# A change to a kernel

A Trainium2 kernel in raw Bass. Each change is traced through the code before it is run; then its result is given, and at the end why.

## The inputs

From the reference program:

~~~python
D_MODEL = 1024
BATCH = 1
SEQ = 1024
DEPTH = 1
N_Q_HEADS = 8
N_KV_HEADS = 2
HEAD_DIM = 64
Q_GROUP = N_Q_HEADS // N_KV_HEADS
ATTN_WIDTH = N_Q_HEADS * HEAD_DIM
KV_WIDTH = N_KV_HEADS * HEAD_DIM
WINDOW = 128
BLOCK = 128
N_BUCKETS = 32
MAX_DISTANCE = 128
NEG_INF = -1e30
SSM_WIDTH = D_MODEL // 2
SSM_GROUP = 16
SSM_GROUPS = SSM_WIDTH // SSM_GROUP
SSM_STATE = 64
DT_MIN = 1e-3
DT_MAX = 1e-1
N_BRANCHES = 2
D_FF = 4 * D_MODEL
IN_WIDTH = ATTN_WIDTH + 2 * KV_WIDTH + SSM_WIDTH + N_BRANCHES * D_MODEL
SPLITS = (ATTN_WIDTH, ATTN_WIDTH + KV_WIDTH, ATTN_WIDTH + 2 * KV_WIDTH,
          ATTN_WIDTH + 2 * KV_WIDTH + SSM_WIDTH, ATTN_WIDTH + 2 * KV_WIDTH + SSM_WIDTH + D_MODEL)
RMS_EPS = 1e-6
CHUNK = 128
A_GROUPS = 8
A_WIDTH = 512
A_HEAD = A_WIDTH // A_GROUPS
B_WIDTH = 512
CONV_WIDTH = 3
C_WIDTH = 512
POOL_WINDOWS = (2, 4, 8, 16)
C_GROUP = C_WIDTH // len(POOL_WINDOWS)
IN_TOTAL = 3 * A_WIDTH + 4 * B_WIDTH + 2 * C_WIDTH + 3 * D_MODEL
LN_EPS = 1e-5
def setup_inputs(seed=0):
    out = dict(first_inputs(seed))
    for name, value in second_inputs(seed + 1).items():
        if name != "x":
            out[name + "_2"] = value
    return out
def setup_inputs(seed=0):
    import zlib
    import numpy as np
    out = dict(_drawn_inputs(seed))
    spreads = {}
    factors = {'sinks': 6.553, 'lam_re': 8.0}
    for name, (base, spread) in spreads.items():
        noise = np.random.default_rng([zlib.crc32(name.encode()), seed]).standard_normal(out[name].shape)
        drawn = base * np.exp(spread * noise) if base else spread * noise
        out[name] = __import__('jax').numpy.asarray(drawn.astype(out[name].dtype))
    for name, factor in factors.items():
        out[name] = (out[name] * factor).astype(out[name].dtype)
    return out
~~~

## The kernel

This version passes the check below. Parts that the changes do not touch are left out, as marked.

~~~python
import concourse.bass as bass
from concourse import mybir
from contextlib import ExitStack
import numpy as np
P = 128
SEQ, D = 1024, 1024
KD = D // P
MT = SEQ // P
HALF = SEQ // 2
HEADS, KV, HD = 8, 2, 64
BUCKETS, WINDOW, MAXD = 32, 128, 128
G, C, NS = 32, 16, 64
# ... lines 13 to 19 left out
CONV = 3
POOLS = (2, 4, 8, 16)
RMS_EPS, LN_EPS = 1e-6, 1e-5
NEG = -1e30
ROWLEN = 3 * P
A_U, A_V, A_Z, B_X, B_B, B_C, B_Z, C_X, C_Z, G_A, G_B, G_C = [0, 512, 1024, 1536, 2048, 2560, 3072, 3584, 4096,
# ... lines 26 to 28 left out
def pair(name, n, dmas=1):
    for i in range(0, n, 2):
        PANELS.append(([(name, i), (name, i + 1)], dmas))
# ... lines 32 to 38 stand in the diff
pair("at", 8, 2)
pair("gl", 4)
# ... lines 41 to 43 left out
SEVEN = [("f", i, 0) for i in range(2, 14)]
# ... lines 45 to 69 left out
MERGE_ORDER = "bca"
# ... lines 71 to 76 stand in the diff
for _p, (_keys, _d) in enumerate(PANELS):
    SLOT.append(len(_slots) % 2)
    if _d:
        _slots.append(_p)
    _sum[SLOT[_p]] += 16 * _d
# ... lines 82 to 88 stand in the diff
for _i in range(2):
    _order.remove(("wo", _i))
# ... lines 91 to 93 left out
UNIT = {key: n for n, key in enumerate(_order)}
LAST_OF = [max(UNIT[key] for key in keys) + 1 for keys, d in PANELS]
# ... lines 96 to 103 stand in the diff
    FILLS += [(("g", 2 * _u), "A0a"), (("pt", _u), "A1")]
# ... lines 105 to 125 left out
OUT_OPENS = (0, 1, 6)
CHUNKS = 4
def out_fills(j, ms=range(4)):
# ... lines 129 to 170 left out
    j, c, what = load
# ... lines 172 to 174 left out
    if (j, what) in ((0, (0, 0)), (2, (1, 1))):
# ... lines 176 to 199 left out
for _key, _buf in FILLS:
    TURN[_key] = COUNT.get(_buf, 0)
# ... lines 202 to 208 stand in the diff
RSTD_ORDER += [("w3", m) for m in range(MT)]
RSTD = {key: n + 1 for n, key in enumerate(RSTD_ORDER)}
def bucket_rows():
    rows = np.zeros((BUCKETS + 1, ROWLEN), np.float32)
    half = BUCKETS // 2
# ... lines 214 to 223 left out
def hybrid_kernel(nc, io, out):
# ... lines 225 to 228 left out
    with ctx:
        arena = ctx.enter_context(nc.sbuf_tensor("arena", [P, 207 * 256], f32))
        ORIGIN = nc.sbuf_base - 207 * KB
        def at(name, shape, kib, dt=f32):
            return nc.alloc_sbuf_tensor_at(name, shape, dt, offset=ORIGIN + int(kib * KB))
        def sem(name):
            return ctx.enter_context(nc.semaphore(name))
        def dram(name, shape):
            return nc.dram_tensor(name, shape, f32, kind="Internal").ap()
        raw = at("raw", [P, 2, KD, 2 * P], 0)
        rawk = at("rawk", [P, 2, KW, W4], 0)
        WH, WL = at("WH", [P, 2, KD, P], 16, f32r), at("WL", [P, 2, KD, P], 24, f32r)
        vec = at("vec", [P, 256], 32)
        KZ = at("KZ", [P, 2 * P], 33, f32r)
# ... lines 243 to 250 stand in the diff
        VC = at("VC", [P, MT, KV, 2, HD], 140.5, f32r)
        vtmp = at("vtmp", [P, SEQ], 156.5)
        ust = [at("ust0", [P, SEQ], 168.5), at("ust1", [P, SEQ], 160.5)]
        bsel, rel = at("bsel", [BUCKETS + 1, ROWLEN], 160.5), at("rel", [BUCKETS + 1, HEADS], 162)
        brow = at("brow", [HEADS, ROWLEN], 162.5)
# ... lines 256 to 329 left out
        M = at("M", [P, KD, SEQ], 66.5)
# ... lines 331 to 344 left out
        def column(n, at_=[0]):
            at_[0] += n
            return vec[:, at_[0] - n:at_[0]]
        cw, cb, psc, sink = column(CONV * KW), column(KW), column(KW), column(HEADS)
        mx, nm, den, es, rd = [column(8) for _ in range(5)]
        ss0, fr0, ssA, frA, ssB, frB, ssC0, ssC1, frC, ssD, frD, ssE, frE = [column(MT) for _ in range(13)]
# ... lines 351 to 356 stand in the diff
               "X0": ctx.enter_context(nc.psum_tensor("X0", [P, 1024], f32)),
               "X1": ctx.enter_context(nc.psum_tensor("X1", [P, 1024], f32))}
        def psum(key):
            b = BUF[key]
            if len(b) == 2:
                return acc[b][:]
            h = "ab".index(b[2])
            return acc[b[:2]][:, HALF * h:HALF * (h + 1)]
# ... lines 365 to 370 left out
        w_in_s = [sem("w_loaded0"), sem("w_loaded1")]
        w_hi, w_lo, tile_done = sem("w_hi"), sem("w_lo"), sem("tile_done")
        evicted = {b: sem("evicted_" + b) for b in COUNT}
        dchain, pchain, achain = sem("dve_chain"), sem("pool_chain"), sem("act_chain")
        x_in = [sem(f"x{m}_loaded") for m in range(MT)]
# ... lines 376 to 382 stand in the diff
        u_out, u_in = [sem("u_stored0"), sem("u_stored1")], [sem("u_loaded0"), sem("u_loaded1")]
# ... lines 384 to 401 left out
        hs_ready, out_hi, out_lo = sem("hidden_squared"), sem("out_split_hi"), sem("out_split_lo")
        a_sum, w_sum, step_done = sem("hidden_sum"), sem("out_weights_sum"), sem("out_step")
        rows2_in, sqC, x2_made = sem("rows2_loaded"), sem("f_squared"), sem("x2_made")
        x2_out = [sem(f"x2_{m}_stored") for m in range(MT)]
        sqD, xn2 = sem("x2_squared"), sem("x2_normed")
        block2_in, ws_in = sem("block2_loaded"), sem("ws_loaded")
# ... lines 408 to 418 left out
        stored = [sem(f"stored{i}") for i in range(3)]
# ... lines 420 to 425 stand in the diff
        def filled(eng, key):
            eng.wait_ge(tile_done, DONE[key])
        def freed(eng, key):
            eng.wait_ge(evicted[BUF[key]], TURN[key] + 1)
# ... lines 430 to 433 left out
        def in_time(t):
# ... lines 435 to 446 stand in the diff
        def seven_weights(p, j):
            quarter = raw[:, SLOT[PANEL_OF["P", p, 0][0]]]
# ... lines 449 to 461 left out
        def last_weights(p, j):
            first, second = M[:, :, 2 * P * p:2 * P * p + P], M[:, :, 2 * P * p + P:2 * P * (p + 1)]
# ... lines 464 to 494 left out
        def load_home(load):
            j, c, what = load
# ... lines 497 to 510 left out
        def step_past(eng, s):
            j, c = STEPS[s]
            if c == CHUNKS - 1:
# ... lines 514 to 519 stand in the diff
            return slice(P * (m % 4), P * (m % 4 + 1))
        @block.sync
        def _(sp):
            state = [0]
            def panel_free(key):
                p = PANEL_AT[key]
                assert p == state[0]
                state[0] += 1
                if p in PANEL_PAST:
                    sp.wait_ge(w_lo, LAST_OF[PANEL_PAST[p]])
                return SLOT[p]
            def panel(key, src):
                s = panel_free(key)
                dst = raw[:, s, 0:DEPTH_K.get(key[0], KD), :]
                sp.dma_start(dst, src).then_inc(w_in_s[s], 16)
# ... lines 535 to 549 stand in the diff
                    for n, name in enumerate(("lam_re", "lam_im")):
# ... lines 551 to 678 left out
            sp.dma_start(post1[:], bass.AP(io["norm_mix_post"].tensor, 0, [[0, P], [1, D]])).then_inc(rows1_in, 16)
            sp.dma_start(pre2[:], bass.AP(io["norm_mlp_pre"].tensor, 0, [[0, P], [1, D]])).then_inc(rows1_in, 16)
# ... lines 681 to 687 left out
            for m in range(2, MT):
# ... lines 689 to 693 left out
                sp.dma_start(xr1[m % 3][:], xv[:, m, :]).then_inc(xr1_in[m % 3], 16)
                if m == 3:
                    fi_panel(2)
            def seven_panel(p, w, col):
# ... lines 698 to 704 stand in the diff
                else:
                    sp.dma_start(a_scr[0, i], S[:, HALF:SEQ]).then_inc(x1_out[T % 3], 16)
# ... lines 707 to 709 left out
            def out_load(load):
                j, c, what = load
# ... lines 712 to 765 left out
            sp.dma_start(post2[:], bass.AP(io["norm_mlp_post"].tensor, 0, [[0, P], [1, D]])).then_inc(rows2_in, 16)
# ... lines 767 to 920 left out
        def _(act):
            state = [0]
# ... lines 923 to 932 left out
            def hi(key):
                assert UNIT[key] == state[0], key
                state[0] += 1
                p, i = PANEL_OF[key]
                if p in HOME:
# ... lines 938 to 954 stand in the diff
                        src = V2WR[:] if key[0] == "v2w" else WOR[:, :, 256 * i:256 * (i + 1)] if key[0] == "wo" else PLR[:]
                    A(whole_home(key), src, ACT.Copy).then_inc(w_hi, 1)
# ... lines 957 to 960 left out
            def seven_hi(p, j):
# ... lines 962 to 966 left out
                if j in (0, 3, 6):
                    act.wait_ge(w_in_s[SLOT[PANEL_OF[key][0]]], LOADED[PANEL_OF[key][0]])
# ... lines 969 to 1019 stand in the diff
            act.dma_start(b_scr, brow[:].rearrange("h (o m) -> h o m", o=1).to_broadcast([HEADS, P, ROWLEN])
                          ).then_inc(b_out, 16)
# ... lines 1022 to 1028 stand in the diff
            A(lam[:, 12, :], lam[:, 10, :], ACT.Sin).then_inc(trig_ready, 1)
            A(lam[:, 13, :], lam[:, 11, :], ACT.Sin).then_inc(trig_ready, 1)
            hi(("u", 0))
            filled(act, ("kv", 0))
            for g in range(KV):
                hp = slice(g * HD, (g + 1) * HD)
                A(KC[g][hp], psum(("kv", 0))[hp], ACT.Copy).then_inc(k_hi, 1)
            hi(("u", 1))
            filled(act, ("kv", 1))
            A(vtmp[:], psum(("kv", 1)), ACT.Copy).then_inc(evicted["A1"], 1)
# ... lines 1039 to 1252 left out
            def pooled_high(t):
# ... lines 1254 to 1256 left out
                A(PH[:], Y[:, t, :], ACT.Copy).then_inc(branch_hi, 1)
            def pooled_scale(t):
                filled(act, ("pl", t, 1))
                if t == 0:
                    act.wait_ge(vec_in, 48)
                for h in range(2):
                    A(Y[:, t, HALF * h:HALF * (h + 1)], psum(("pl", t, h)), ACT.Copy, scale=psc[:, t:t + 1]
                      ).then_inc(evicted[BUF["pl", t, h]], 1)
            def b_high(t):
                act.wait_ge(b_product, 4)
                A(BVH[t // 2][:, t % 2, :], Y[:, t, :], ACT.Copy).then_inc(branch_hi, 1)
# ... lines 1268 to 1489 left out
        def _(dve):
# ... lines 1491 to 1498 left out
            def link(ins):
                after(mark(ins))
# ... lines 1501 to 1509 left out
            def lo(key):
                assert UNIT[key] == state[0], key
                state[0] += 1
                p, i = PANEL_OF[key]
# ... lines 1514 to 1521 stand in the diff
                    if p in HOME:
                        src = V2WR[:] if key[0] == "v2w" else WOR[:, :, 256 * i:256 * (i + 1)] if key[0] == "wo" else PLR[:]
                    TT(low, src, high.bitcast(f32), ALU.subtract).then_inc(w_lo, 1)
            def seven_lo(p, j):
# ... lines 1526 to 1528 left out
                dve.wait_ge(w_hi, UNIT[key] + 1)
                TT(seven_home(WL, p, j), seven_weights(p, j), seven_home(WH, p, j).bitcast(f32), ALU.subtract).then_inc(w_lo, 1)
            def seven_sums(p, ns):
# ... lines 1532 to 1535 left out
                if ns[0] == 0:
                    dve.wait_ge(w_in_s[SLOT[panel]], LOADED[panel])
# ... lines 1538 to 1543 left out
            def follow(key):
                r = RING[key] + 1
                if r < len(RING_KEYS) and UNIT[RING_KEYS[r]] == state[0]:
# ... lines 1547 to 1590 stand in the diff
            lo(("kv", 1))
# ... lines 1592 to 1594 left out
            for b in range(4):
                for g2 in range(2):
# ... lines 1597 to 1600 left out
                    nc.vector.tensor_copy(Cr[pp, 4 * b:4 * b + 4, :], re).then_inc(evicted["X0"] if final else c_ready, 1)
# ... lines 1602 to 1788 left out
            def seven_dve(p, j):
# ... lines 1790 to 1830 left out
                if kind == "b" and n in (1, 2):
                    freed(dve, key)
                    X, G = Y[:, 2 * i + h, cols], CG[h][:, cols]
# ... lines 1834 to 1877 left out
            def hidden_square(T):
# ... lines 1879 to 1885 left out
                S = stage[T % 3][:]
                TT(S, S, S, ALU.mult).then_inc(hs_ready, 1)
            def hidden_sum(q, n):
# ... lines 1889 to 1899 stand in the diff
                                        (1, S[:, 0], E[:, second], ALU.subtract), (3, O[:, second], S[:, 1], ALU.subtract))[n]
                TT(S[:, dst], left, right, op).then_inc(a_sum, 1)
# ... lines 1902 to 2065 left out
            for s in range(2, len(STEPS)):
# ... lines 2067 to 2074 left out
                if s == STEP[4, 1]:
                    for m in range(4):
# ... lines 2077 to 2083 stand in the diff
                if 1 <= r < 5:
# ... lines 2085 to 2160 left out
            def a_space(t):
# ... lines 2162 to 2167 left out
                for h in range(2):
                    S = psum(("sg", t, h))
                    link(STT(S.rearrange("p (n t) -> p n t", n=KW), S.rearrange("p (n t) -> p n t", n=KW), lng[:, t:t + 1],
                             bsb[:, t:t + 1, :].to_broadcast([P, KW, P]), ALU.mult, ALU.add))
                    X = Y[:, t, HALF * h:HALF * (h + 1)]
                    TT(X, X, S, ALU.mult).then_inc(evicted[BUF["sg", t, h]], 1)
            dve.wait_ge(vec_in, 48)
            seven_run(1)
            def w3_sum(n):
                q = [[w3_quarter(W3R, k, h) for h in range(2)] for k in range(2)]
                for i in ((0, 1), (3,), (), (2,))[n]:
# ... lines 2179 to 2188 left out
            def w3_low(n):
                src, low, high = W3_SPLIT[n]
# ... lines 2191 to 2217 left out
            def merge(s, f):
# ... lines 2219 to 2224 left out
                G = M[:, f, :] if s == "b" else (GC if s == "c" else GA)[f][:]
# ... lines 2226 to 2279 left out
        def _(pe):
            mm = nc.tensor.matmul
            state = [0]
            def begin(key):
                if TURN[key]:
                    pe.wait_ge(evicted[BUF[key]], TURN[key])
            def end(ins, *keys):
                for key in keys:
                    assert FILLS[state[0]][0] == key, (FILLS[state[0]], key)
                    state[0] += 1
                ins.then_inc(tile_done, len(keys))
# ... lines 2291 to 2304 left out
            def half_passes(key, x, h, low, late):
                r, kb, dst = RING[key] % 2, DEPTH_K.get(key[0], KD), psum(key)[:, HALF * h:HALF * (h + 1)]
                for k in range(kb):
                    mm(dst, WH[:, r, k, :], x(k, h)[0], start=(k == 0), stop=False)
                low()
                for k in range(kb):
                    mm(dst, WL[:, r, k, :], x(k, h)[0], start=False, stop=False)
                late()
                for k in range(kb):
                    last = mm(dst, WH[:, r, k, :], x(k, h)[1], start=False, stop=(k == kb - 1))
                return last
            def half_tile(key, x, h, ks=None):
                kb, dst = DEPTH_K.get(key[0], KD), psum(key)
                if dst.shape[1] > HALF:
                    dst = dst[:, HALF * h:HALF * (h + 1)]
                for k in ks or range(kb):
                    last = product(dst, key, x, k, h)
                return last
            def tile(key, x, each=None):
                begin(key)
                pe.wait_ge(w_lo, UNIT[key] + 1)
                for k in range(DEPTH_K.get(key[0], KD)):
                    if each:
                        each(k)
                    for h in range(2):
                        last = product(psum(key)[:, HALF * h:HALF * (h + 1)], key, x, k, h)
                end(last, key)
            def two_tiles(first, second, x, each, late=1):
                kb = DEPTH_K.get(first[0], KD)
                for ks in (range(kb - late), range(kb - late, kb)):
                    for key in (first, second):
                        if ks[0] == 0:
                            begin(key)
                            pe.wait_ge(w_lo, UNIT[key] + 1)
# ... lines 2339 to 2344 left out
            def turn_tokens(key, src):
                begin(key)
# ... lines 2347 to 2403 stand in the diff
                for t in range(4):
# ... lines 2405 to 2521 left out
            tile(("at", 0), ao)
            tile(("at", 1), ao)
            pe.wait_ge(u_in[1], 16)
            chunk_inputs(1)
            tile(("at", 2), ao)
            tile(("at", 3), ao)
# ... lines 2528 to 2532 left out
            tile(("at", 4), ao)
# ... lines 2534 to 2538 left out
                tile(("at", f), ao)
# ... lines 2540 to 2561 left out
                return token_tile(psum(("wo", m))[:, W4 * n:W4 * (n + 1)], xb_tokens, lambda k: WOH[n][:, k, :],
                                  lambda k: WOL[n][:, k, :], m,
                                  (lambda k: pe.wait_ge(ml_ready, k + 1)) if m == 0 and n == 0 else None, ks=ks)
# ... lines 2565 to 2588 left out
            def token_lows():
                for m in (6, 7):
                    freed(pe, ("t1", m))
# ... lines 2592 to 2684 left out
            def v2_tile(m, ks=range(KD)):
# ... lines 2686 to 2688 left out
                if m == 0:
                    for k in ks:
                        if k == KW:
                            pe.wait_ge(w_lo, UNIT["v2w", 1] + 1)
# ... lines 2693 to 2700 left out
            t2_turn(6)
# ... lines 2702 to 2708 stand in the diff
            end(last, ("ws", 0))
# ... lines 2710 to 2715 left out
            last.then_inc(v2_front, 1)
# ... lines 2717 to 2766 left out
        def _(pool):
            TT, TS = nc.gpsimd.tensor_tensor, nc.gpsimd.tensor_scalar
            chain = [0]
            def link(ins):
                chain[0] += 1
                ins.then_inc(pchain, 1)
                pool.wait_ge(pchain, chain[0])
            made = [0]
# ... lines 2775 to 2778 left out
            def rstd(key, dst, src, eps=RMS_EPS):
                made[0] += 1
                assert RSTD[key] == made[0]
                link(TS(dst, src, eps, None, ALU.add))
# ... lines 2783 to 2791 stand in the diff
            FR, FI, NRR, RHO, MINUS = (lam[:, n, :] for n in (16, 17, 18, 19, 20))
# ... lines 2793 to 2862 left out
            link(TT(RHO, RHO, RHO, ALU.mult))
# ... lines 2864 to 2869 stand in the diff
            while m < CH:
# ... lines 2871 to 2934 left out
            for m in range(MT):
# ... lines 2936 to 2938 left out
                pool.wait_ge(rstd_made, made[0])
                TT(col(lnm, m), col(lnm, m), col(lnr, m), ALU.mult).then_inc(ln_mid, 1)
            for t in range(MT):
                pool.wait_ge(sqE, 4 * (t // 2) + 3 + t % 2)
                link(TS(col(frE, t), col(ssE, t), col(ssD, t), RMS_EPS, ALU.add, ALU.add))
# ... lines 2944 to 2950 stand in the diff
def shape_constants():
# ... lines 2952 to 2962 stand in the diff
    out = nc.dram_tensor("out", (1, SEQ, D), mybir.dt.float32, kind="ExternalOutput").ap()
# ... lines 2964 to 2966 left out
~~~

## The check

Each version is built for the chip and then run in the instruction-level simulator with its race detector on. The run must end, and the outputs must be finite and agree with the reference within bounds. A version can fail by a data race, a semaphore race, a deadlock, NaN or inf, wrong values, a read of memory that it has not written, or a refusal by the build. The simulator fills memory that was never written with NaN and refuses most reads of bytes that still belong to an earlier tile.

## Change 1, to the kernel above

~~~diff
--- before.py
+++ after.py
@@ -32,7 +32,7 @@
 def single(name, n):
     for i in range(n):
         PANELS.append(([(name, i)], 1))
-pair("q", 4, 2)
+pair("q", 4)
 pair("kv", 2)
 pair("u", 4)
 pair("g", 32)
@@ -71,6 +71,7 @@
 for _n in MERGE_ORDER:
     pair(_n + "p", 8)
 WHOLE = ("wo", "v2w", "plw", "P")
+OWN_HOME = (("q", 2), ("q", 3))
 DEPTH_K = {"at": KW, "gl": KW, "sb": KW, "ap": KW, "bp": KW, "cp": KW}
 UNIT, PANEL_OF, LAST_OF, LOADED, RING, RING_KEYS = {}, {}, [], [], {}, []
 _sum, SLOT, _slots = [0, 0], [], []
@@ -82,7 +83,7 @@
     LOADED.append(_sum[SLOT[_p]])
     for _i, _key in enumerate(_keys):
         PANEL_OF[_key] = (_p, _i)
-        if _key[0] not in WHOLE:
+        if _key[0] not in WHOLE and _key not in OWN_HOME:
             RING[_key] = len(RING_KEYS)
             RING_KEYS.append(_key)
 _order = [key for keys, d in PANELS for key in keys]
@@ -96,8 +97,10 @@
 PANEL_AT = {keys[0]: p for p, (keys, d) in enumerate(PANELS)}
 HOME = [p for p, (keys, d) in enumerate(PANELS) if not d]
 PANEL_PAST = {p: _slots[n - 2] for n, p in enumerate(_slots) if n >= 2}
-FILLS = [(("t", m), ("X0", "X1", "A0", "A1")[m if m < 4 else 2 + m % 2]) for m in range(MT)]
-FILLS += [(("q", 0), "X0"), (("q", 1), "X1"), (("q", 2), "A0"), (("brow", 0), "X1"), (("q", 3), "A1"),
+CHUNK_AT = (0, 256, 512, 1024)
+X_PIECES, X_LOWS = 8, 3
+FILLS = [(key, "A1b") for n in range(3) for key in (("mc", n), ("ms", n))]
+FILLS += [(("q", 0), "X0"), (("q", 1), "X1"), (("q", 2), "A0"), (("q", 3), "A1"), (("brow", 0), "X1"),
           (("ct", 0), "X0"), (("ct", 1), "X1"), (("kv", 0), "A0"), (("kv", 1), "A1"), (("u", 0), "A0"),
           (("vt", 0), "X0"), (("u", 1), "A1"), (("u", 2), "A0"), (("s", 0), "X0"), (("u", 3), "A1")]
 for _u in range(16):
@@ -202,7 +205,7 @@
     COUNT[_buf] = TURN[_key] + 1
 def turns_before(key, buf):
     return sum(1 for k, b in FILLS[:DONE[key] - 1] if b == buf)
-RSTD_ORDER = [("x", m) for m in range(MT)] + [(n, m) for m in range(MT) for n in ("wo", "x1")]
+RSTD_ORDER = [("x", n) for n in range(3)] + [(n, m) for m in range(MT) for n in ("wo", "x1")]
 for _m in range(MT):
     RSTD_ORDER += [("fo", _m)] + ([("x2", _m - 1)] if _m % 4 else []) + ([("x2", _m)] if _m % 4 == 3 else [])
 RSTD_ORDER += [("v2", m) for m in range(MT)]
@@ -243,8 +246,11 @@
         ident = at("ident", [P, P], 34)
         XH = [at("XH0", [P, KD, HALF], 36.5, f32r), at("XH1", [P, KD, HALF], 68.5, f32r)]
         XL = [at("XL0", [P, KD, HALF], 52.5, f32r), at("XL1", [P, KD, HALF], 84.5, f32r)]
-        xtok = at("xtok", [P, MT, D], 100.5)
-        pre1, xn_a, junk_a = at("pre1", [P, D], 132.5), at("xn_a", [P, 2, D], 136.5), at("junk_a", [P, D], 144.5)
+        rawq = at("rawq", [P, 4, KD, P], 0)
+        XT = [at(f"XT{n}", [P, KD, CHUNK_AT[n + 1] - CHUNK_AT[n]], 100.5 + 32 * CHUNK_AT[n] / SEQ) for n in range(3)]
+        SQ = [at("SQ0", [P, KD, 256], 178.5), at("SQ1", [P, KD, 256], 186.5), at("SQ2", [P, KD, HALF], 178.5)]
+        WQH, WQL = at("WQH", [P, 2, KD, P], 132.5, f32r), at("WQL", [P, 2, KD, P], 140.5, f32r)
+        ones = at("ones", [P, P], 164)
         QC = [at("Q20", [P, 4, SEQ], 100.5, f32r), at("Q21", [P, 4, SEQ], 116.5, f32r)]
         KC = [at("K20", [P, SEQ], 132.5, f32r), at("K21", [P, SEQ], 136.5, f32r)]
         KL = at("KL", [P, SEQ], 202.5, f32r)
@@ -351,6 +357,7 @@
         half_neg = column(1)
         group = column(KV)
         bn, ag, lnr = column(6 * MT), column(2 * MT), column(MT)
+        gain = column(KD)
         lnm, lng = ss0, fr0[:, 0:KW]
         acc = {"A0": ctx.enter_context(nc.psum_tensor("A0", [P, 1024], f32)),
                "A1": ctx.enter_context(nc.psum_tensor("A1", [P, 1024], f32)),
@@ -376,7 +383,7 @@
         id_in, pre1_in, bs_in, sink_in, vec_in = (sem("identity_loaded"), sem("pre1_loaded"), sem("bucket_rows_loaded"),
                                                   sem("sink_loaded"), sem("vectors_loaded"))
         rstd_made, ln_var = sem("rstd_made"), sem("ln_var")
-        sq0, xn0 = sem("x_squared"), sem("x_normed")
+        sq0, sq_sum = sem("x_squared"), sem("x_squares_summed")
         xt_hi, rel_set = sem("xt_hi"), sem("rel_set")
         q_hi, k_hi, v_hi, q_lo = sem("q_hi"), sem("k_hi"), sem("v_hi"), sem("q_lo")
         b_out, b_in = sem("b_stored"), sem("b_loaded")
@@ -420,6 +427,7 @@
         fg_in, xr3_in = rows1_in, x_in[4:8]
         v2_front, a_active = sem("v2_front_done"), sem("a_active")
         ln_mid, v2w_in = angle_ready, bs_in
+        q_in, x_scaled, x_lows, ones_set = (ws_in, rows2_in), hs_ready, v2_front, rel_set
         gate_b_in, gate_c_in = x_in[0:2], x_in[2:4]
         W3_IN = (id_in, pre1_in, wo_in, pl_in)
         block = ctx.enter_context(nc.Block())
@@ -435,12 +443,10 @@
             return t.rearrange("p (h t) -> p h t", t=TAU)
         def by_time(t):
             return t.rearrange("p (t h) -> p h t", t=TAU)
-        def unit_of(t, key, i):
-            if key[0] == "q":
-                return t.rearrange("p k (a j d) -> p k a j d", a=2, j=2)[:, :, :, i, :]
+        def unit_of(t, i):
             return t[:, :, i * P:(i + 1) * P]
-        def unit_home(t, key):
-            return t.rearrange("p k (a d) -> p k a d", a=2) if key[0] == "q" else t
+        def q_home(first, second, t):
+            return (first, second)[t // 2][:, t % 2]
         def seven_home(t, p, j):
             q = (7 * p + j + FIRST_HOME[run_of(p)[1]]) % 4
             return t[:, q // 2, KW * (q % 2):KW * (q % 2) + KW, :]
@@ -514,6 +520,10 @@
                 filled(eng, ("S", j, 3))
             else:
                 eng.wait_ge(step_done, s + 1 - sum(1 for i in range(s) if STEPS[i][1] == CHUNKS - 1))
+        def xh_part(t, n, ks):
+            sl = slice(CHUNK_AT[n] % HALF, (CHUNK_AT[n + 1] - 1) % HALF + 1)
+            return t[n // 2][:, ks, sl]
+        PIECES = [(0, slice(2 * i, 2 * i + 2)) for i in range(4)] + [(n, slice(4 * i, 4 * i + 4)) for n in (1, 2) for i in range(2)]
         def wide(t):
             return t.rearrange("p (h t) -> p h t", h=2)
         def tok(m):
@@ -535,15 +545,27 @@
             w1 = io["w_in"].rearrange("o (k p) n -> p (o k) n", p=P)
             w2 = io["w_in_2"].rearrange("o (k p) n -> p (o k) n", p=P)
             xv = io["x"].rearrange("b (m p) d -> p (b m) d", p=P)
-            qw = io["w_in"][:, :, 0:512].rearrange("o (k p) (a n) -> a p (o k) n", p=P, a=2)
-            for i in range(2):
-                for m in range(4 * i, 4 * i + 4):
-                    sp.dma_start(xtok[:, m, :], xv[:, m, :]).then_inc(x_in[m], 16)
-                    if m == 0:
-                        sp.dma_start(pre1[:], bass.AP(io["norm_mix_pre"].tensor, 0, [[0, P], [1, D]])).then_inc(pre1_in, 16)
-                s = panel_free(("q", 2 * i))
-                for a in range(2):
-                    sp.dma_start(raw[:, s, :, a * P:(a + 1) * P], qw[a][:, :, P * i:P * (i + 1)]).then_inc(w_in_s[s], 16)
+            def x_piece(i):
+                n, ks = PIECES[i]
+                sp.dma_start(XT[n][:, ks, :], io[f"x_t{n}"][:, ks, :]).then_inc(x_in[i], 16)
+            def q_tile(t):
+                if t % 2 == 0:
+                    panel_free(("q", t))
+                sp.dma_start(rawq[:, t], io["w_q_t"][t]).then_inc(w_in_s[t // 2] if t % 2 else q_in[t // 2], 16)
+            for i in range(4):
+                x_piece(i)
+            q_tile(0)
+            sp.dma_start(gain, io["mix_pre_t"]).then_inc(pre1_in, 16)
+            q_tile(1)
+            for i in (4, 5):
+                x_piece(i)
+            q_tile(2)
+            q_tile(3)
+            for i in (6, 7):
+                x_piece(i)
+            sp.dma_start(bsel[:], io["bucket_rows"]).then_inc(bs_in, 16)
+            sp.dma_start(rel[0:BUCKETS], io["rel_bias"]).then_inc(bs_in, 16)
+            sp.dma_start(sink, bass.AP(io["sinks"].tensor, 0, [[0, P], [1, HEADS]])).then_inc(sink_in, 16)
             with nc.allow_non_contiguous_dma("small parameters"):
                 for g2 in range(2):
                     dst = slice(g2 * NS, (g2 + 1) * NS)
@@ -698,7 +720,7 @@
                 panel(("P", p, 0), w[:, :, col:col + 256])
             def h_store(T):
                 S, i = stage[T % 3], T // 2
-                sp.wait_ge(hs_ready, T + 1)
+                sp.wait_ge(hs_ready, X_PIECES + T + 1)
                 if T % 2:
                     sp.dma_start(a_scr[5:7, i].rearrange("a p c -> p a c"), S[:].rearrange("p (a c) -> p a c", a=2)
                                  ).then_inc(x1_out[T % 3], 16)
@@ -938,17 +960,20 @@
                     if key[0]:
                         act.wait_ge(*{("wo", 0): (wo_in, 16), ("wo", 1): (sink_in, 32), ("plw", 0): (pl_in, 16),
                                       ("v2w", 1): (v2w_in, 48)}[key])
+                elif key in (("q", 0), ("q", 2)):
+                    act.wait_ge(q_in[key[1] // 2], 16)
                 else:
                     act.wait_ge(w_in_s[SLOT[p]], LOADED[p])
-                if key in RING:
+                if key[0] == "q":
+                    A(q_home(WH, WQH, i + 2 * SLOT[p]), rawq[:, key[1]], ACT.Copy).then_inc(w_hi, 1)
+                elif key in RING:
                     r, kb = RING[key], DEPTH_K.get(key[0], KD)
                     if r >= 2:
                         filled(act, RING_KEYS[r - 2])
                     for run, name, follow_keys in RUNS:
                         if key in follow_keys:
                             filled(act, ("P", run[-1], 4 + 2 * follow_keys.index(key)))
-                    A(unit_home(WH[:, r % 2, 0:kb, :], key), unit_of(raw[:, SLOT[p], 0:kb, :], key, i),
-                      ACT.Copy).then_inc(w_hi, 1)
+                    A(WH[:, r % 2, 0:kb, :], unit_of(raw[:, SLOT[p], 0:kb, :], i), ACT.Copy).then_inc(w_hi, 1)
                 else:
                     src = (rawk if key[0] == "v2w" else raw)[:, SLOT[p]]
                     if p in HOME:
@@ -969,51 +994,55 @@
                 else:
                     act.wait_ge(s_made, 4 * p + {1: 1, 2: 2, 4: 3, 5: 4}[j])
                 if run[0] and q < 4:
-                    act.wait_ge(v2_front, 1)
+                    act.wait_ge(v2_front, X_LOWS + 1)
                 else:
                     filled(act, (name, 2 + q // 2) if q < 4 else ("P", run[0] + (q - 4) // 7, (q - 4) % 7))
                 A(seven_home(WH, p, j), seven_weights(p, j), ACT.Copy).then_inc(w_hi, 1)
             act.dma_start(ident[:], io["eye"]).then_inc(id_in, 16)
-            act.dma_start(bsel[:], io["bucket_rows"]).then_inc(bs_in, 16)
-            act.dma_start(rel[0:BUCKETS], io["rel_bias"]).then_inc(bs_in, 16)
-            act.dma_start(sink, bass.AP(io["sinks"].tensor, 0, [[0, P], [1, HEADS]])).then_inc(sink_in, 16)
             def mean_square(n, src, junk, dst, signal):
                 if n:
                     act.wait_ge(signal, n)
                 A(junk, src, ACT.Square, scale=1.0 / 32, accum_out=dst).then_inc(signal, 1)
-            def x_square(m):
-                act.wait_ge(x_in[m], 16)
-                mean_square(m, xtok[:, m, :], junk_a[:], ss0[:, m:m + 1], sq0)
             def xt_high(tag, m, dst):
                 filled(act, (tag, m))
                 A(dst, psum((tag, m)).rearrange("p (k t) -> p k t", k=KD), ACT.Copy).then_inc(xt_hi, 1)
-            def x_high(m):
-                xt_high("t", m, XH[m // 4][:, :, tok(m)])
-            for m in range(4):
-                x_square(m)
+            def x_square(i):
+                n, ks = PIECES[i]
+                act.wait_ge(x_in[i], 16)
+                if i == 6:
+                    filled(act, ("mc", 1))
+                A(SQ[n][:, ks, :], XT[n][:, ks, :], ACT.Square, scale=1.0 / 32).then_inc(sq0, 1)
+            def x_high(i):
+                n, ks = PIECES[i]
+                act.wait_ge(x_scaled, i + 1)
+                A(xh_part(XH, n, ks), XT[n][:, ks, :], ACT.Copy).then_inc(xt_hi, 1)
+            for i in range(4):
+                x_square(i)
+            hi(("q", 0))
             x_high(0)
-            x_high(1)
-            hi(("q", 0))
-            x_high(2)
-            x_high(3)
+            hi(("q", 1))
+            for i in range(1, 4):
+                x_high(i)
             x_square(4)
-            hi(("q", 1))
             x_square(5)
+            hi(("q", 2))
+            hi(("q", 3))
+            x_high(4)
+            x_high(5)
             x_square(6)
             x_square(7)
-            for m in range(4, MT):
-                x_high(m)
+            x_high(6)
+            x_high(7)
             def q_high(t):
                 filled(act, ("q", t))
                 for g in range(KV):
                     hp = slice(g * HD, (g + 1) * HD)
                     A(QC[g][hp, t, :], psum(("q", t))[hp], ACT.Copy).then_inc(q_hi, 1)
-            hi(("q", 2))
             q_high(0)
-            hi(("q", 3))
             q_high(1)
             hi(("kv", 0))
             q_high(2)
+            q_high(3)
             filled(act, ("brow", 0))
             A(brow[:], psum(("brow", 0))[0:HEADS, 0:ROWLEN], ACT.Copy).then_inc(evicted["X1"], 1)
             freed(act, ("brow", 0))
@@ -1022,7 +1051,6 @@
             act.wait_ge(ssm_loaded, 16 * 17)
             A(lam[:, 3, :], lam[:, 2, :], ACT.Exp).then_inc(dt_ready, 1)
             hi(("kv", 1))
-            q_high(3)
             act.wait_ge(angle_ready, 1)
             A(lam[:, 5, :], lam[:, 4, :], ACT.Exp).then_inc(trig_ready, 1)
             act.wait_ge(angle_ready, 3)
@@ -1514,8 +1542,8 @@
                 dve.wait_ge(w_hi, UNIT[key] + 1)
                 if key in RING:
                     r, kb = RING[key] % 2, DEPTH_K.get(key[0], KD)
-                    TT(unit_home(WL[:, r, 0:kb, :], key), unit_of(raw[:, SLOT[p], 0:kb, :], key, i),
-                       unit_home(WH[:, r, 0:kb, :], key).bitcast(f32), ALU.subtract).then_inc(w_lo, 1)
+                    TT(WL[:, r, 0:kb, :], unit_of(raw[:, SLOT[p], 0:kb, :], i), WH[:, r, 0:kb, :].bitcast(f32),
+                       ALU.subtract).then_inc(w_lo, 1)
                 else:
                     high, low = whole_home(key)
                     src = (rawk if key[0] == "v2w" else raw)[:, SLOT[p]]
@@ -1547,44 +1575,65 @@
                     lo(RING_KEYS[r])
             def rstd(*key):
                 dve.wait_ge(rstd_made, RSTD[key])
+            nc.vector.memset(ones[:], 1.0).then_inc(ones_set, 1)
             nc.vector.memset(rel[BUCKETS:BUCKETS + 1, :], NEG).then_inc(rel_set, 1)
-            xt = [0]
+            xt = [len(PIECES)]
+            state[0] += 4
             def xt_low(tag, m, dst, high):
                 xt[0] += 1
                 dve.wait_ge(xt_hi, xt[0])
                 TT(dst, psum((tag, m)).rearrange("p (k t) -> p k t", k=KD), high.bitcast(f32), ALU.subtract
                    ).then_inc(evicted[BUF[tag, m]], 1)
-            def x_norm(m):
-                if m == 0:
-                    dve.wait_ge(pre1_in, 16)
-                if m >= 2:
-                    filled(dve, ("t", m - 2))
-                rstd("x", m)
-                STT(xn_a[:, m % 2, :], xtok[:, m, :], fr0[:, m:m + 1], pre1[:], ALU.mult, ALU.mult).then_inc(xn0, 1)
-            def x_low(m):
-                xt_low("t", m, XL[m // 4][:, :, tok(m)], XH[m // 4][:, :, tok(m)])
-            for m in range(3):
-                x_norm(m)
-            x_low(0)
-            x_norm(3)
-            lo(("q", 0))
-            for m in range(1, 4):
-                x_low(m)
-            x_norm(4)
-            lo(("q", 1))
-            for m in range(5, MT):
-                x_norm(m)
-                x_low(m - 1)
-            x_low(7)
+            def x_mean(n):
+                m, count = CHUNK_AT[n] // P, (CHUNK_AT[n + 1] - CHUNK_AT[n]) // P
+                filled(dve, ("mc", n))
+                TS(fr0[:, m:m + count], psum(("mc", n))[:, 0:count], RMS_EPS, None, ALU.add).then_inc(evicted["A1b"], 1)
+            def x_scale(i):
+                n, ks = PIECES[i]
+                width = CHUNK_AT[n + 1] - CHUNK_AT[n]
+                filled(dve, ("ms", n))
+                for k in range(ks.start, ks.stop):
+                    ins = STT(XT[n][:, k, :], XT[n][:, k, :], gain[:, k:k + 1], psum(("ms", n))[:, 0:width], ALU.mult, ALU.mult)
+                ins.then_inc(x_scaled, 1)
+            def x_low(n, half):
+                ks = slice(4 * half, 4 * half + 4)
+                dve.wait_ge(xt_hi, (2 * half + 2, 4 + half + 1, 6 + half + 1)[n])
+                TT(xh_part(XL, n, ks), XT[n][:, ks, :], xh_part(XH, n, ks).bitcast(f32), ALU.subtract
+                   ).then_inc(*((x_lows, 1) if half else (evicted["A1b"], 1)))
+            def squares_sum(n, depth):
+                dve.wait_ge(sq0, 2 * n + 4)
+                for d in depth:
+                    S = SQ[n]
+                    ins = TT(S[:, 0:d, :], S[:, 0:d, :], S[:, d:2 * d, :], ALU.add)
+                    if d == depth[-1]:
+                        ins.then_inc(sq_sum, 1)
+                    else:
+                        link(ins)
+            x_mean(0)
+            dve.wait_ge(pre1_in, 16)
+            for i in range(4):
+                x_scale(i)
+            x_low(0, 0)
+            x_low(0, 1)
+            squares_sum(1, (4, 2))
+            x_mean(1)
+            x_scale(4)
+            x_scale(5)
+            x_low(1, 0)
+            x_low(1, 1)
+            squares_sum(2, (4, 2, 1))
+            x_mean(2)
+            x_scale(6)
+            x_scale(7)
+            x_low(2, 0)
+            x_low(2, 1)
             def q_low(t):
                 for g in range(KV):
                     hp, other = slice(g * HD, (g + 1) * HD), slice((1 - g) * HD, (2 - g) * HD)
                     dve.wait_ge(q_hi, 2 * t + g + 1)
                     TT(QC[g][other, t, :], psum(("q", t))[hp], QC[g][hp, t, :].bitcast(f32), ALU.subtract
                        ).then_inc(*((evicted[BUF["q", t]], 1) if g else (q_lo, 1)))
-            lo(("q", 2))
             q_low(0)
-            lo(("q", 3))
             q_low(1)
             lo(("kv", 0))
             q_low(2)
@@ -1889,11 +1938,11 @@
                 E, O, S = stage[2 * q % 3], stage[(2 * q + 1) % 3], SB[q % 2]
                 first, second = slice(0, HALF), slice(HALF, SEQ)
                 if n == 0:
-                    dve.wait_ge(hs_ready, 2 * q + 1)
+                    dve.wait_ge(hs_ready, X_PIECES + 2 * q + 1)
                     if q >= 2:
                         sums_stored(dve, q - 2)
                 if n == 1:
-                    dve.wait_ge(hs_ready, 2 * q + 2)
+                    dve.wait_ge(hs_ready, X_PIECES + 2 * q + 2)
                 if n >= 2:
                     dve.wait_ge(a_sum, 4 * q + n)
                 dst, left, right, op = ((2, E[:, second], E[:, first], ALU.subtract), (0, E[:, first], O[:, first], ALU.add),
@@ -2077,7 +2126,7 @@
                         freed(dve, ("S", 1, m))
                         differences[0] = mark(TT(part(m, 0), part(m, 0), part(4 + m, 1), ALU.subtract))
                 if r == -1:
-                    dve.wait_ge(rows2_in, 32)
+                    dve.wait_ge(rows2_in, 48)
                     after(differences[0])
                     for m in range(4):
                         join(4, m, part(m, 0), part(m, 0))
@@ -2347,57 +2396,89 @@
                 for k in range(KD):
                     last = nc.tensor.transpose(psum(key)[:, k * P:(k + 1) * P], src[:, k * P:(k + 1) * P], ident[:])
                 end(last, key)
+            def mean_squares(n, ks):
+                begin(("mc", n))
+                for k in ks:
+                    if n == 0:
+                        pe.wait_ge(sq0, k // 2 + 1)
+                    elif k == 0:
+                        pe.wait_ge(sq_sum, n)
+                    for t in range((CHUNK_AT[n + 1] - CHUNK_AT[n]) // P):
+                        last = mm(psum(("mc", n))[:, t:t + 1], SQ[n][:, k, t * P:(t + 1) * P], ones[:, 0:1], start=(k == 0 and t == 0),
+                                  stop=(k == ks[-1]), skip_group_check=True)
+                end(last, ("mc", n))
+            def scale_rows(n):
+                begin(("ms", n))
+                pe.wait_ge(rstd_made, RSTD["x", n])
+                for t in range((CHUNK_AT[n + 1] - CHUNK_AT[n]) // P):
+                    m = CHUNK_AT[n] // P + t
+                    last = mm(psum(("ms", n))[:, t * P:(t + 1) * P], fr0[:, m:m + 1].to_broadcast([P, P]), ident[:], start=(t == 0),
+                              stop=True, skip_group_check=True)
+                end(last, ("ms", n))
+            def q_weights(t):
+                return q_home(WH, WQH, t), q_home(WL, WQL, t)
+            def q_pass(t, n, what, ks=range(KD), opens=False, closes=False):
+                high, low = q_weights(t)
+                weights, moving = dict(hh=(high, XH), lh=(low, XH), hl=(high, XL))[what]
+                dst = psum(("q", t))[:, CHUNK_AT[n]:CHUNK_AT[n + 1]]
+                for k in ks:
+                    last = mm(dst, weights[:, k, :], xh_part(moving, n, k), start=opens and n != 1 and k == 0,
+                              stop=closes and k == KD - 1, skip_group_check=True)
+                return last
+            pe.wait_ge(ones_set, 1)
+            for i in range(10):
+                mm(psum(("mc", 0))[:, 0:P], ones[:], ones[:], start=True, stop=True)
+            mean_squares(0, range(KD))
             pe.wait_ge(id_in, 16)
-            def x_turn(m):
-                pe.wait_ge(xn0, m + 1)
-                turn_tokens(("t", m), xn_a[:, m % 2, :])
-            def q_half(t, h, ks=None):
-                if h == 0 and (ks is None or ks[0] == 0):
-                    begin(("q", t))
-                    pe.wait_ge(w_lo, UNIT["q", t] + 1)
-                for m in (2, 3):
-                    freed(pe, ("t", 4 * h + m))
-                return half_tile(("q", t), xa, h, ks)
-            def q_passes(t, h):
-                def token_lows():
-                    for m in (2, 3):
-                        freed(pe, ("t", 4 * h + m))
-                if h == 0:
-                    begin(("q", t))
+            scale_rows(0)
+            for i in range(4):
+                ks = range(2 * i, 2 * i + 2)
+                pe.wait_ge(xt_hi, i + 1)
+                for t in range(2):
                     pe.wait_ge(w_hi, UNIT["q", t] + 1)
-                pe.wait_ge(xt_hi, 4 * h + 4)
-                return half_passes(("q", t), xa, h, lambda: pe.wait_ge(w_lo, UNIT["q", t] + 1), token_lows)
-            def q_first():
-                r, dst = RING["q", 0] % 2, psum(("q", 0))[:, 0:HALF]
-                begin(("q", 0))
-                pe.wait_ge(w_hi, UNIT["q", 0] + 1)
-                for piece in range(2):
-                    pe.wait_ge(xt_hi, 2 * piece + 2)
-                    sl = slice(2 * P * piece, 2 * P * (piece + 1))
-                    for k in range(KD):
-                        mm(dst[:, sl], WH[:, r, k, :], XH[0][:, k, sl], start=(k == 0 and piece == 0), stop=False,
-                           skip_group_check=True)
-                pe.wait_ge(w_lo, UNIT["q", 0] + 1)
-                for k in range(KD):
-                    mm(dst, WL[:, r, k, :], XH[0][:, k, :], start=False, stop=False, skip_group_check=True)
-                for m in (2, 3):
-                    freed(pe, ("t", m))
-                for k in range(KD):
-                    mm(dst, WH[:, r, k, :], XL[0][:, k, :], start=False, stop=(k == KD - 1), skip_group_check=True)
-            for m in range(4):
-                x_turn(m)
-            q_first()
-            for m, ks in ((4, range(2)), (5, range(2, 5)), (6, range(5, 6)), (7, range(6, KD))):
-                x_turn(m)
-                q_half(1, 0, ks)
-            end(q_passes(0, 1), ("q", 0))
-            end(q_half(1, 1), ("q", 1))
-            tile(("q", 2), xa)
+                    q_pass(t, 0, "hh", ks, opens=True)
+                if i:
+                    pe.wait_ge(w_lo, UNIT["q", 0] + 1)
+                    q_pass(0, 0, "lh", range(0 if i == 1 else 2 * i, 2 * i + 2))
+            pe.wait_ge(w_lo, UNIT["q", 1] + 1)
+            q_pass(1, 0, "lh")
+            pe.wait_ge(x_lows, 1)
+            for t in range(2):
+                q_pass(t, 0, "hl", closes=True)
+            mean_squares(1, range(2))
+            for t in (2, 3):
+                pe.wait_ge(w_hi, UNIT["q", t] + 1)
+                q_pass(t, 0, "hh", opens=True)
+                q_pass(t, 0, "hl")
+                pe.wait_ge(w_lo, UNIT["q", t] + 1)
+                q_pass(t, 0, "lh", closes=True)
+                if t == 2:
+                    scale_rows(1)
+            for t in range(4):
+                if t == 0:
+                    pe.wait_ge(xt_hi, 6)
+                q_pass(t, 1, "hh", opens=True)
+                q_pass(t, 1, "lh")
+            mean_squares(2, range(1))
+            pe.wait_ge(x_lows, 2)
+            for t in range(4):
+                q_pass(t, 1, "hl", closes=True)
+                if t == 1:
+                    scale_rows(2)
+            for t in range(4):
+                for half in range(2):
+                    ks = range(4 * half, 4 * half + 4)
+                    if t == 0:
+                        pe.wait_ge(xt_hi, 7 + half)
+                    q_pass(t, 2, "hh", ks, opens=True)
+                    q_pass(t, 2, "lh", ks)
+            pe.wait_ge(x_lows, 3)
+            for t in range(4):
+                end(q_pass(t, 2, "hl", closes=True), ("q", t))
             pe.wait_ge(bs_in, 32)
-            pe.wait_ge(rel_set, 1)
+            pe.wait_ge(rel_set, 2)
             begin(("brow", 0))
             end(mm(psum(("brow", 0))[0:HEADS, 0:ROWLEN], rel[:], bsel[:], start=True, stop=True), ("brow", 0))
-            tile(("q", 3), xa)
             pe.wait_ge(ssm_loaded, 16 * 17)
             for n in range(2):
                 begin(("ct", n))
@@ -2702,7 +2783,7 @@
             t2_turn(7)
             for m in (2, 3):
                 end(v2_tile(m), ("v2", m))
-            pe.wait_ge(ws_in, 16)
+            pe.wait_ge(ws_in, 32)
             begin(("ws", 0))
             for g in range(8):
                 last = nc.tensor.transpose(psum(("ws", 0))[:, g * P:(g + 1) * P], wsr[:, g, :], ident[:])
@@ -2783,9 +2864,22 @@
                 TT(dst, dst, half_neg, ALU.pow).then_inc(rstd_made, 1)
             def col(t, m):
                 return t[:, m:m + 1]
-            for m in range(MT):
-                pool.wait_ge(sq0, m + 1)
-                rstd(("x", m), col(fr0, m), col(ss0, m))
+            def x_rstd(n):
+                made[0] += 1
+                assert RSTD["x", n] == made[0]
+                m, count = CHUNK_AT[n] // P, (CHUNK_AT[n + 1] - CHUNK_AT[n]) // P
+                freed(pool, ("mc", n))
+                c = fr0[:, m:m + count]
+                TT(c, c, half_neg.to_broadcast([P, count]), ALU.pow).then_inc(rstd_made, 1)
+            def q_low_weights(t):
+                pool.wait_ge(w_hi, UNIT["q", t] + 1)
+                TT(q_home(WL, WQL, t), rawq[:, t], q_home(WH, WQH, t).bitcast(f32), ALU.subtract).then_inc(w_lo, 1)
+            x_rstd(0)
+            for t in range(3):
+                q_low_weights(t)
+            x_rstd(1)
+            q_low_weights(3)
+            x_rstd(2)
             LR, LI, DT, ZR, MAG, PHI = (lam[:, n, :] for n in (0, 1, 3, 4, 5, 6))
             T1, T2, T3, RED, REDC, SN, CS = (lam[:, n, :] for n in (7, 8, 9, 10, 11, 12, 13))
             AR, AI = lam[:, 14, :], lam[:, 15, :]
@@ -2864,6 +2958,7 @@
             for _n in range(3):
                 cmul(CS, SN, CS, SN, CS, SN, T1, T2)
             unit(CS, SN)
+            filled(pool, ("ms", 2))
             link(nc.gpsimd.memset(RC[:, :, 0:1], 1.0))
             link(nc.gpsimd.memset(RS[:, :, 0:1], 0.0))
             m = 1
@@ -2944,7 +3039,7 @@
                 made[0] += 1
                 assert RSTD["w3", t] == made[0]
                 TT(col(frE, t), col(frE, t), half_neg, ALU.pow).then_inc(rstd_made, 1)
-INPUTS = ["x", "norm_mix_pre", "norm_mix_post", "norm_mlp_pre", "norm_mlp_post", "w_in", "rel_bias", "sinks", "lam_re",
+INPUTS = ["x", "norm_mix_post", "norm_mlp_pre", "norm_mlp_post", "w_in", "rel_bias", "sinks", "lam_re",
           "lam_im", "log_dt", "b_re", "b_im", "c_re", "c_im", "d_skip", "w_glu", "w_attn_branch", "w_ssm_branch",
           "w_out", "w_ff_in", "w_ff_out", "norm_g_2", "w_in_2", "ln_g_2", "ln_b_2", "w_s_2", "b_s_2", "conv_w_2",
           "conv_b_2", "w_pool_2", "pool_scale_2", "w_pa_2", "w_pb_2", "w_pc_2", "w_o_2", "final_g_2"]
@@ -2952,11 +3047,19 @@
     window = np.array([[w / min(t + 1, w) for t in range(16)] for w in POOLS], np.float32)
     return {"eye": np.eye(P, dtype=np.float32), "eye16": np.tile(np.eye(C, dtype=np.float32), (2, 1)),
             "bucket_rows": bucket_rows(), "window_scale": window}
+def laid_out(inputs):
+    x = np.asarray(inputs["x"])[0].T.reshape(KD, P, SEQ).transpose(1, 0, 2)
+    q = np.asarray(inputs["w_in"])[0, :, 0:HEADS * HD].reshape(KD, P, KV, HEADS // KV, HD)
+    more = {f"x_t{n}": x[:, :, CHUNK_AT[n]:CHUNK_AT[n + 1]] for n in range(3)}
+    more["w_q_t"] = q.transpose(3, 1, 0, 2, 4).reshape(4, P, KD, P)
+    more["mix_pre_t"] = np.asarray(inputs["norm_mix_pre"])[0].reshape(KD, P).T
+    return {name: np.ascontiguousarray(a) for name, a in more.items()}
 def kernel(**inputs):
     import concourse.bacc as bacc
     from concourse.bass_utils import run_bass_kernel_spmd
     nc = bacc.Bacc("TRN2", target_bir_lowering=False, num_devices=1)
     arrays = {name: np.ascontiguousarray(inputs[name]) for name in INPUTS}
+    arrays.update(laid_out(inputs))
     arrays.update(shape_constants())
     io = {name: nc.dram_tensor(f"in_{name}", a.shape, mybir.dt.from_np(a.dtype), kind="ExternalInput").ap()
           for name, a in arrays.items()}
~~~

### Trace

1. Hunks in order.
 - `pair("q", 4)` now has one counted DMA per panel. `OWN_HOME` keeps no ring entry for q2 and q3.
 - `FILLS` drops the "t" tiles, adds six fills of "A1b", and puts q3 before brow. `RSTD_ORDER` has three x entries.
 - SBUF: `rawq`, `XT`, `SQ`, `WQH`/`WQL` and `ones` appear, and `gain` joins `vec`.
 - Semaphores: `sq_sum` replaces `xn0`. `q_in`, `x_scaled`, `x_lows` and `ones_set` alias later semaphores.
 - SP loads a transposed x and pre-arranged q weights. bsel, rel and sink move to its queue.
 - ACT squares and splits x, DVE sums and scales, PE forms means and row broadcasts, and Pool makes rstd and the q low weights.
 - Offsets are added on `hs_ready`, `v2_front`, `rows2_in`, `ws_in`. Pool gains `filled(pool, ("ms", 2))`. Host layout is added.

2. Space, in KiB.
 - `rawq` is 4*8*128*4 B = 16, the same 0..16 as `raw`. The t pairs coincide with slots 0 and 1.
 - XT0 is 100.5..108.5, XT1 108.5..116.5, XT2 116.5..132.5. WQH is 132.5..140.5 and WQL 140.5..148.5.
 - SQ0 is 178.5..186.5, SQ1 186.5..194.5, and SQ2 covers both. `ones` is 164..164.5; brow is 162.5..164, so they only touch.
 - `vec` columns with KW = 4: 12+4+4+8 = 28, five of 8 = 40, thirteen of 8 = 104, then 1+2+48+16+8 = 75, and gain 8. The sum is 255 of 256, so it fits.

3. Do the host layouts name the right elements? Old unit i took columns a*256 + i*64 + d. `q.transpose(3, 1, 0, 2, 4)` gives [unit, p, k, a, d], which is the same set in the same order. `x_t{n}` is [p, k, token]. `mix_pre_t` is [p, k], which matches `gain[:, k:k + 1]`. The values agree.

4. Weight semaphores. Panels 0 and 1 give LOADED = 16 on slots 0 and 1. q1 and q3 increment `w_in_s`, while q0 and q2 increment `q_in`. ACT waits on the matching one. The kv panel on slot 0 waits `w_lo` >= 2, after Pool has read rawq 0 and 1. The u panel waits for 4. Pool gives `w_lo` 1..4, each after `w_hi`, and DVE skips four units with `state[0] += 4`. Can DVE's fifth increment mix with Pool's? `lo(("kv", 0))` follows `q_low(1)`, which needs filled q1, and PE had waited for `w_lo` >= 4 before that. No overlap.

5. kv0 is ring entry 0, so `if r >= 2` gives no wait before it overwrites q0's `WH[:, 0]`. ACT runs `q_high(0)` and `q_high(1)` first, each waiting for its q tile; kv1 comes later still. u0 is ring 2 and waits kv0. DVE's low write follows through q_hi. Both halves are released.

6. Fill order: PE ends mc0, ms0, mc1, ms1, mc2, ms2, q0, q1, q2, q3, brow, exactly `FILLS`. A1b evictions: x_mean(0) 1, x_low(0,0) 2, x_mean(1) 3, x_low(1,0) 4, x_mean(2) 5, x_low(2,0) 6. The begins wait 0,1,2,3,4,5. Pool's `freed` waits 1,3,5.

7. Does `x_low(0,0)` release ms0 while x_scale(2) and (3) might still read it? PE also waits `x_lows` >= 1 before mc1. That needs xt_hi 4, and so x_scaled 4. For n=1, PE has waited xt_hi 6 before mc2. Every piece has finished reading.

8. q3 holds A1, and A1b is its second bank; `q_pass` never calls `begin`. Chunks 0 and 1 write columns 0..511, bank A1a. Chunk 2 writes A1b, but t=0 has already waited `xt_hi` 8, so x_scaled is 8 and ms2 has been read. DVE's earlier A1b reads meet PE writes in X0, X1, A0 or A1a, all different banks. No collision.

9. Accumulation bits. Chunk 0 starts at k=0 and clears its bank. Chunk 1 has no start, so its untouched columns are overwritten and then added to, as the Trainium skill's PSUM page states for clear bits. Chunk 2 starts its own bank. In mc only k=0, t=0 starts; column 1 then overwrites. The bits that the ten warm-up products set are cleared by that start. Passes: q0 "lh" runs 0..3, 4..5, 6..7; the others run all eight. All three products occur once per k.

10. Arithmetic. Square with 1/32 sums to the mean. Tokens land on partitions, and `fr0` broadcast against `ident` gives each token's rstd on every row. SQ1 is folded 8→4→2 and read with range(2); SQ2 is folded to 1 and read with range(1). The intermediate folds use `link`.

11. Buffer reuse. x_square(6) writes over SQ0 and x_square(7) over SQ1, both after `filled(act, ("mc", 1))`, when PE has read SQ0 and SQ1 for mc0 and mc1. x_scale writes XT in place after its mean, hence after its squares. x_low reads XT after xt_hi, which implies the scaling completed. QC over XT follows filled q0, behind `x_lows` >= 3. K20 and VC over WQH/WQL follow kv tiles. RC/RS memsets wait for ms2. Whether other unseen tiles at 178.5..194.5 are written earlier cannot be read from the printed lines.

12. Cycle check. ACT hi(q2) and hi(q3) need only loads. Pool reaches x_rstd(1) after `w_hi` 3; PE's scale_rows(1) needs `rstd_made` 2. DVE then scales 4 and 5, ACT makes xt_hi 6, and PE opens chunk 1. ACT x_square(6) needs mc1, which PE ended before. mc2 needs sq_sum 2, from sq0 8 and x_low(1,1). x_rstd(2) follows x_mean(2), then ms2, and xt_hi 7 and 8. Nothing waits backwards.

13. Aliased counts. hs_ready gets 8 extra, and both printed users add X_PIECES. v2_front gets 3 extra, covered by X_LOWS. rows2_in goes 32 to 48 and ws_in 16 to 32. rel_set: `ones` is the first increment, rel the second, and PE waits 1 and then 2. xt_hi stays at 8, matching `xt = [len(PIECES)]`. x_in, pre1_in, bs_in and sink_in totals are unchanged.

14. Pool's x_rstd reads `half_neg` with no linked operation of its own before it; the line that writes half_neg is left out, so its ordering stays open. Pool's subtract has SBUF operands only, and the PSUM reads are on DVE, one PSUM tensor each. Both are legal.

15. Weighing: no printed line yields a fault. The riskiest new access is q3's chunk 2 over the ms2 rows in A1b, closed by `pe.wait_ge(xt_hi, 7 + half)`. Residual risk lies in unseen tiles under SQ, unseen waits on aliased semaphores, and the half_neg write. The forecast is a pass.

Verdict before the run: it passes the check (chance of passing: 77 in 100).

### Result

The version passed the check.

## Why change 1 passed

A near version failed with a semaphore race:

~~~text
SemaphoreRace: SP (I-333) increments semaphore 132:vectors_loaded from 16 to 32 and is not ordered after Activation (I-1235)'s wait for it >= 16, which can be met by SP (I-307) (incremented it to 16) and also by this update: on hardware the wait may pass after either.
~~~

From that version to this one:

~~~diff
--- before.py
+++ after.py
@@ -428,5 +428,5 @@
         v2_front, a_active = sem("v2_front_done"), sem("a_active")
         ln_mid, v2w_in = angle_ready, bs_in
-        q_in, x_scaled, x_lows, ones_set = (ws_in, vec_in), hs_ready, v2_front, rel_set
+        q_in, x_scaled, x_lows, ones_set = (ws_in, rows2_in), hs_ready, v2_front, rel_set
         gate_b_in, gate_c_in = x_in[0:2], x_in[2:4]
         W3_IN = (id_in, pre1_in, wo_in, pl_in)
@@ -1287,5 +1287,5 @@
                 filled(act, ("pl", t, 1))
                 if t == 0:
-                    act.wait_ge(vec_in, 64)
+                    act.wait_ge(vec_in, 48)
                 for h in range(2):
                     A(Y[:, t, HALF * h:HALF * (h + 1)], psum(("pl", t, h)), ACT.Copy, scale=psc[:, t:t + 1]
@@ -2127,5 +2127,5 @@
                         differences[0] = mark(TT(part(m, 0), part(m, 0), part(4 + m, 1), ALU.subtract))
                 if r == -1:
-                    dve.wait_ge(rows2_in, 32)
+                    dve.wait_ge(rows2_in, 48)
                     after(differences[0])
                     for m in range(4):
@@ -2221,5 +2221,5 @@
                     X = Y[:, t, HALF * h:HALF * (h + 1)]
                     TT(X, X, S, ALU.mult).then_inc(evicted[BUF["sg", t, h]], 1)
-            dve.wait_ge(vec_in, 64)
+            dve.wait_ge(vec_in, 48)
             seven_run(1)
             def w3_sum(n):
~~~

The riskiest point is the reuse of later load semaphores for q tiles. `q_tile(2)` raises `q_in[1]` to 16 and Activation waits for 16 in `hi(("q", 2))`. The wait is sound only if every later increment is ordered behind it or behind the increment it counts.

The near version had `(ws_in, vec_in)`. SP (I-307) is likely `q_tile(2)`, I-1235 likely that Activation wait, and I-333 likely a vector load, whose line is left out. I-333 raised `vec_in` from 16 to 32 with nothing placing it after the wait or after I-307's increment. Thresholds of 64 corrected the totals, not this order. The message states the deciding rule. The skill's DMA page gives the chip hazard: two DMAs in flight on one semaphore can fill each other's count.

This version uses `rows2_in`. Its `post2` load stands far later on SP, after `h_store` and the panel loads. `sp.wait_ge(w_lo, LAST_OF[PANEL_PAST[p]])` for the first u panel needs 4. Pool's fourth low follows `w_hi` 4, which Activation gives after its q2 wait. The total becomes `dve.wait_ge(rows2_in, 48)`, and the `vec_in` waits return to 48. The simulator pass shows no chip run.

The trace in hindsight. The forecast was right. Step 13 came nearest: it counted "rows2_in goes 32 to 48" but did not ask whether later increments follow Activation's wait for 16 or the increment it counts, the point on which the near version failed. Step 5 is false: "kv0 is ring entry 0, so `if r >= 2` gives no wait" and "u0 is ring 2". `OWN_HOME` drops only q2 and q3, so q0, q1, kv0, kv1, u0 are entries 0, 1, 2, 3, 4; kv0 does wait for q0's tile, and u0 for kv0's. Steps 11, 14 and 15 left open tiles under SQ, the `half_neg` write and unseen waits; the result settles these for the checker only.

To carry over. When a change lends a DMA semaphore to an earlier load, check beyond the raised totals: each later increment must be ordered after the borrower's wait or after the increments that wait counts.
